# Two conditioned layers with attention, convolution and pooling mixers and feed-forward blocks

A Trainium2 kernel in raw Bass, and a series of changes to it. Each change is traced through the code, then its result is given.

The kernel runs two conditioned layers over 512 tokens: the first mixes by attention with context and by convolution, the second by window pooling, and each ends in a feed-forward block. Weights stream through two buffers, `w_raw[:, 0, :]` and `w_raw[:, 1, :]`; the scalar engine writes a high part to `w_hi`, the vector engine writes the remainder to `w_lo`, and `product` combines them in three matmuls. For the first mixer the tensor, scalar and vector engines walk the same list `MIX`, whose units include slot matmuls ("mm"), evacuations ("ev"), weight splits ("sp"), head tiles and attention steps. Hand-written semaphores order the engines: `w_loaded`, `w_hi_done` and `w_split` carry a weight slot forward, `mm_done` and `evac` guard the PSUM pairs, and `t_ready` and `t_read` guard the shared bank `pT`. GpSimd sums the conditioning products, and the sync engine issues most loads.

## The inputs

The reference program's inputs, by name, type and shape:

~~~text
x: float32 [1, 512, 1024]
c: float32 [1, 1024]
ctx: float32 [1, 256, 1024]
c_ctx: float32 [1024]
ada_w: float32 [2, 1024, 6144]
ada_b: float32 [2, 6144]
mix_norm: float32 [2, 1024]
ffn_norm: float32 [2, 1024]
even_w_in: float32 [1, 1024, 2560]
even_q_gain: float32 [1, 128]
even_k_gain: float32 [1, 128]
even_conv_w: float32 [1, 3, 512]
even_w_out: float32 [1, 1024, 1024]
odd_pool_w: float32 [1, 4, 256, 256]
odd_pool_scale: float32 [1, 1024]
ffn_w_up: float32 [2, 1024, 5632]
ffn_conv_w: float32 [2, 3, 2816]
ffn_conv_b: float32 [2, 2816]
ffn_w_down: float32 [2, 2816, 1024]
~~~

## The kernel

This version passes the check below. Parts that the changes do not touch are left out, as marked.

~~~python
import numpy as np
import concourse.bass as bass
from concourse import mybir
from contextlib import ExitStack
from typing import NamedTuple
P = 128
D, SEQ, CTX = 1024, 512, 256
KT = D // P
TT = SEQ // P
HQ, HKV, HD = 4, 2, 128
KEYS = CTX + SEQ
JT = KEYS // P
FF = 2816
FT = FF // P
PARTS = [(0, 8), (8, 8), (16, 6)]
WINDOWS = (2, 4, 8, 16)
PAD = 8
EPS = 1e-6
GRID_W = 64
THETA = 10000.0
W_IN_COLS = [0, 512, 768, 256, 1536, 2048, 1024, 1792, 2304, 1280]
OUT0 = 10
FFN_SLOTS = FT + 4 * len(PARTS)
FFN_N = [OUT0 + 4, OUT0 + 4 + FFN_SLOTS + 1]
POOL_N = OUT0 + 4 + FFN_SLOTS
N_SLOTS = FFN_N[1] + FFN_SLOTS
ADA_SLOTS = 8
ADA_RING = 3
W_BEFORE = [2, 3]
C_C, C_CC, C_ADAB, C_MIXN, C_FFNN, C_POOL, C_QG, C_KG, C_ECW = 0, 8, 16, 112, 128, 144, 152, 153, 154
C_ROWS = [128, 38, 88, 88]
SH1, SC1, G1, SH2, SC2, G2 = range(0, 48, 8)
def c_fcw(layer, tap):
    return 256 + 128 * layer + tap * FT
def c_fcb(layer):
    return 256 + 128 * layer + 3 * FT
def last_gen(n):
    if n == 0:
        return 6
    if n == 1:
        return 8
    return n + 8 if n < POOL_N else n + 11
def mixer_schedule():
# ... lines 44 to 49 left out
            attention.setdefault(t0 + 2 * q + 2, []).insert(0, ("pn", h, q))
        for j in range(JT):
            attention.setdefault(t0 + 9 + j, []).extend([("tr", h, j)] + ([("pv", h, j - 1)] if j else []))
        attention.setdefault(t0 + 15, []).extend([("pv", h, JT - 1), ("o", h)])
    head_tiles = {
        1: {2: [("st", 0)], 3: [("st", 1)], 5: [("rot", 0)], 6: [("rot", 1), ("qf", 0)], 7: [("qf", 1)]},
        2: {0: [("st", 2), ("st", 3)], 1: [("st", 4), ("qf", 2)], 3: [("rot", 3)], 4: [("rot", 4), ("qf", 3)],
            5: [("qf", 4)]},
        4: {0: [("st", 5)], 1: [("st", 6)], 5: [("rot", 5)], 6: [("rot", 6), ("qf", 5)], 7: [("qf", 6)]}}
    ada_steps = {(2, 0): 0, (3, 4): 1, (5, 0): 2, (6, 4): 3, (8, 0): 4, (9, 4): 5, (11, 4): 6, (13, 0): 7}
    conv = {5: ("cvc", 0), 6: ("cvb", 0), 8: ("cvc", 1), 9: ("cvb", 1)}
    for n in range(OUT0 + 4):
        for k in range(8):
            s.extend(attention.get(8 * (n - 3) + k, []))
            s.append(("mm", n, k))
            s.extend(head_tiles.get(n, {}).get(k, []))
            if (n, k) in ada_steps:
                s.append(("ada", ada_steps[n, k]))
            if n and k % 2 == 0:
                s.append(("sp", n + 1, k // 2))
        s.append(("ev", n))
        if n in conv:
            s.append(conv[n])
    return s
MIX = mixer_schedule()
T_USE = {u: i for i, u in enumerate(u for u in MIX if u[0] in ("ada", "tr") or u[0] in ("st", "rot") and u[1] >= 5)}
T_FFN0 = len(T_USE)
T_OUT = T_FFN0 + 12
T_READY = {u: i for i, u in enumerate(u for u in T_USE if u[0] != "ada")}
AUX_USE = {u: i + 2 for i, u in enumerate(u for u in MIX if u[0] in ("st", "rot") and u[1] < 5)}
AUX_NORM = [1, 2 + len(AUX_USE), 3 + len(AUX_USE), 4 + len(AUX_USE)]
SC_USE = {u: i for i, u in enumerate(u for u in MIX if u[0] == "sc")}
ROTS = [u for u in MIX if u[0] == "rot"]
ADA0 = 8
ADA1 = 12
BY_POOL = (6, 7)
POOL_ORDER = BY_POOL + tuple(range(6))
# ... lines 87 to 93 left out
START = [("tokens", 0), ("tokens", 1), ("ada", 0), ("tokens", 2), ("ada", 1), ("tokens", 3), ("ada", 2),
         ("tokens", 4), ("tokens", 5), ("ada", 3), ("ada", 4), ("ada", 5), ("ada", 6), ("ada", 7)]
def slot_at(n0, i=0, u=0):
    g0 = last_gen(n0)
    return Slot(n0 + u + 2 * i, (n0 + u) % 2, (n0 + u) // 2 + i, g0 + u + 2 * i, (g0 + u) % 2, (g0 + u) // 2 + i)
def build(nc, x, c, ctx, c_ctx, ada_w, ada_b, mix_norm, ffn_norm, w_in, q_gain, k_gain, conv_w, w_out,
          pool_w, pool_scale, w_up, fconv_w, fconv_b, w_down, ident_d, perm_d, rope_d, edge_counts_d, out):
    f32, f32r = mybir.dt.float32, mybir.dt.float32r
    ALU, ACT, AX = mybir.AluOpType, mybir.ActivationFunctionType, mybir.AxisListType
    with ExitStack() as stack:
        def sb(name, shape, dt=f32):
            return stack.enter_context(nc.sbuf_tensor(name, shape, dt))
        def sem(name):
            return stack.enter_context(nc.semaphore(name))
# ... lines 108 to 110 left out
        QK = HQ * SEQ + HKV * KEYS
# ... lines 112 to 142 left out
        WP = SEQ + 2 * PAD
# ... lines 144 to 149 left out
        pair = [stack.enter_context(nc.psum_tensor(f"pair{i}", [P, 2, SEQ], f32)) for i in range(2)]
        pS = stack.enter_context(nc.psum_tensor("pS", [P, 2, SEQ], f32))
        pT = stack.enter_context(nc.psum_tensor("pT", [P, SEQ], f32))
        pO = stack.enter_context(nc.psum_tensor("pO", [P, SEQ], f32))
# ... lines 154 to 156 left out
        x_loaded = [sem(f"x_loaded{i}") for i in range(3)]
        w_loaded = [sem(f"w_loaded{i}") for i in range(2)]
        ada_loaded = [sem(f"ada_loaded{i}") for i in range(2)]
        count_loaded = sem("count_loaded")
        rows_zero, set_up = sem("rows_zero"), sem("set_up")
        mm_done = sem("mm_done")
        evac = [sem(f"evac{i}") for i in range(2)]
        ada_mm = sem("ada_mm")
        w_hi_done, w_split = sem("w_hi_done"), sem("w_split")
        w_quarter = sem("w_quarter")
        t_ready, t_read = sem("t_ready"), sem("t_read")
        aux_ready = sem("aux_ready")
        aux_read = [sem(f"aux_read{i}") for i in range(3)]
        prod_done = sem("prod_done")
        acc_done = sem("acc_done")
        ada_ready = sem("ada_ready")
        ada3_loaded, row_copied, ada_cols = sem("ada3_loaded"), sem("row_copied"), sem("ada_cols")
        silu_done, mods_done, gains_done = sem("silu_done"), sem("mods_done"), sem("gains_done")
        ctx_ss, ctx_std, ctx_scaled = sem("ctx_ss"), sem("ctx_std"), sem("ctx_scaled")
        ctxa_full, ctxa_half, ctxa_ready = sem("ctxa_full"), sem("ctxa_half"), sem("ctxa_ready")
        sq_ready, ss_added = sem("sq_ready"), sem("ss_added")
        n_ready, a_half, a_ready = sem("n_ready"), sem("a_half"), sem("a_ready")
        pad_ready, pool_full = sem("pad_ready"), sem("pool_full")
        win_seq, win_summed = sem("win_seq"), sem("win_summed")
        qsq_ready, qn_ready, q_full, q_half, q_done = (
            sem("qsq_ready"), sem("qn_ready"), sem("q_full"), sem("q_half"), sem("q_done"))
        v_half = sem("v_half")
        s_ready, s_max, s_read, p_ready = sem("s_ready"), sem("s_max"), sem("s_read"), sem("p_ready")
        pt_half, pv_done, o_half, o_read = sem("pt_half"), sem("pv_done"), sem("o_half"), sem("o_read")
        cc_ready, y_half, cv_ready = sem("cc_ready"), sem("y_half"), sem("cv_ready")
# ... lines 187 to 191 left out
        def aux_wait(eng, u):
            if u >= 3:
                eng.wait_ge(aux_read[u % 3], u // 3)
# ... lines 195 to 197 left out
        def bank_evacuated(g):
            return evac[g % 2], 2 * (g // 2)
        def pairs(eng, trips, body, unroll=False):
            if unroll:
                for i in range(trips):
                    body(i)
            else:
                with eng.Fori(0, trips) as i:
                    body(i)
        def bank_done(s, v):
            return evac[s.gr], 2 * s.gh + v + 1
        def apad(k):
            return apads[k % 2 + (2 if k in BY_POOL else 0)]
        def pooled(k):
            return sq[:, k % 2, :] if k in BY_POOL else gp[:, k % 2, 1:1 + SEQ]
# ... lines 213 to 223 left out
        def edges(row):
            return row.rearrange("p (a t) -> p a t", t=8)[:, 0:SEQ // 8:SEQ // 8 - 1, :]
        def q_raw(i):
            return tmp[:, 2 * (i % 3), :] if i < 5 else tbl[:, 2, :] if i == 5 else cb[:, 0, :]
        def q_sq(i):
            return tmp[:, 2 * (i % 3) + 1, :] if i < 5 else tbl[:, 3, :] if i == 5 else cb[:, 1, :]
        def q_view(t, i):
            if i not in (2, 3, 4):
                h = i if i < 2 else i - 3
                return t[:, h * SEQ:(h + 1) * SEQ]
            keys = t[:, HQ * SEQ:].rearrange("p (h t) -> p h t", h=HKV)
            return keys[:, :, 0:CTX] if i == 2 else keys[:, i - 3, CTX:KEYS]
        def q_src(i):
            return q_raw(i).rearrange("p (h t) -> p h t", h=HKV) if i == 2 else q_raw(i)
        def stat_bank(unit):
            return aux[AUX_USE[unit] % 3] if unit in AUX_USE else pT[:, :]
        def stat_ready(unit):
            return (aux_ready, AUX_USE[unit] + 1) if unit in AUX_USE else (t_ready, T_READY[unit] + 1)
        def stat_read(unit):
            if unit in AUX_USE:
                u = AUX_USE[unit]
                return aux_read[u % 3], u // 3 + 1
            return t_read, T_USE[unit] + 1
        final_tiles = tmp[:, 2:6, :]
        FINAL_N = N_SLOTS - 4
        block = stack.enter_context(nc.Block())
        @block.sync
        def _(sp):
            sp.dma_start(ident[:], ident_d).then_inc(const_loaded, 16)
            sp.wait_ge(rows_zero, 1)
            stage_rows = acc[:, 0, :].rearrange("p (a b) -> p a b", a=4)
            def rows(t, r, src):
                n = src.shape[0]
                sp.dma_start(stage_rows[r:r + n, t, :], src).then_inc(rows_loaded, 16)
                return r + n
            r = rows(0, 0, c.rearrange("a (k p) -> (a k) p", p=P))
# ... lines 260 to 268 left out
                r = rows(2 + l, 0, fconv_w[l].rearrange("t (k p) -> (t k) p", p=P))
                rows(2 + l, r, fconv_b[l:l + 1].rearrange("a (k p) -> (a k) p", p=P))
            ada_v = ada_w[0].rearrange("(k p) n -> p k n", p=P)
            def load(r, src):
                nk = src.shape[1]
                for k in (0, nk // 2):
                    sp.dma_start(w_raw[:, r, k * 256:(k + nk // 2) * 256].rearrange("p (k n) -> p k n", n=256),
                                 src[:, k:k + nk // 2, :]).then_inc(w_loaded[r], 16)
            for kind, i in START:
                if (kind, i) == ("ada", 4):
                    sp.wait_ge(set_up, 1)
                    sp.dma_start(perm, perm_d).then_inc(rope_loaded, 16)
                    sp.dma_start(tbl[:, 0:2, :], rope_d.rearrange("p (a t) -> p a t", a=2)).then_inc(rope_loaded, 16)
                if kind == "tokens":
                    if i >= 3:
                        sp.wait_ge(mm_done, i - 2)
                    src = x[0, i * P:(i + 1) * P, :] if i < TT else ctx[0, (i - TT) * P:(i - TT + 1) * P, :]
                    sp.dma_start(stage[:, i % 3, :], src).then_inc(x_loaded[i % 3], 16)
                else:
                    if i >= ADA_RING:
                        sp.wait_ge(ada_mm, i - ADA_RING + 1)
                    for k in (0, 2):
                        sp.dma_start(ada_slot[i % ADA_RING][:, k * 512:(k + 2) * 512]
                                     .rearrange("p (k n) -> p k n", n=512),
                                     ada_v[:, i % 2 * 4 + k:i % 2 * 4 + k + 2, i // 2 * 512:(i // 2 + 1) * 512])\
                            .then_inc(ada_slot_loaded[i % ADA_RING], 16)
            in_v = w_in[0].rearrange("(k p) n -> p k n", p=P)
            out_v = w_out[0].rearrange("(k p) n -> p k n", p=P)
            for n in range(OUT0 + 4):
                if n < 2:
                    sp.wait_ge(ada_mm, 6 + n)
                else:
                    sp.wait_ge(w_split, n - 1)
                src = in_v[:, :, W_IN_COLS[n]:W_IN_COLS[n] + 256] if n < OUT0 else \
                    out_v[:, :, (n - OUT0) * 256:(n - OUT0 + 1) * 256]
                load(n % 2, src)
            for l in range(2):
# ... lines 306 to 308 left out
                for j0, nk in PARTS:
                    def up(i):
                        for u in range(2):
                            s = slot_at(n0, i, u)
                            sp.wait_ge(w_split, s.n - 1)
                            for g in range(2):
                                sp.dma_start(w_raw[:, s.r, :].rearrange("p (k g n) -> p k g n", k=KT, g=2)[:, :, g, :],
                                             up_v[:, :, g, j0 + 2 * i + u, :]).then_inc(w_loaded[s.r], 16)
                    pairs(sp, nk // 2, up)
                    n0 += nk
                    def down(i):
                        for u in range(2):
                            s = slot_at(n0, i, u)
                            sp.wait_ge(w_split, s.n - 1)
                            load(s.r, down_v[:, j0:j0 + nk, 2 * i + u, :])
                    pairs(sp, 2, down)
                    n0 += 4
                if l == 0:
                    sp.wait_ge(w_split, POOL_N - 1)
                    load(POOL_N % 2, pool_w[0].rearrange("g (t p) n -> p (g t) n", p=P))
                    sp.dma_start(tbl_flat[:, 3 * WP:3 * WP + 16 * len(WINDOWS)], edge_counts_d)\
                        .then_inc(count_loaded, 16)
            out_v2 = out[0].rearrange("(b p) (m n) -> p m b n", p=P, n=P)
            for m in range(KT):
                sp.wait_ge(t_read, T_OUT + m + 1)
                sp.dma_start(out_v2[:, m], tmp[:, m % 2, :].rearrange("p (b n) -> p b n", b=TT))\
                    .then_inc(out_sent[m % 2], 16)
            for i in range(2):
                sp.wait_ge(out_sent[i], 16 * KT // 2)
        @block.gpsimd
        def _(pool):
            src0 = ada_w[0].rearrange("(k p) (b n) -> p k b n", p=P, n=512)
            src1 = ada_w[1].rearrange("(k p) (b n) -> p k b n", p=P, n=512)
            def chunk(src, col_block, q):
                pool.dma_start(ada_raw[:, q % 2, :].rearrange("p (k n) -> p k n", k=2),
                               src[:, 2 * q:2 * q + 2, col_block, :]).then_inc(ada_loaded[q % 2], 16)
            def ada_sum(b, src, col_block, next_src, next_block, first=False):
                for q in range(4):
                    w = ada_raw[:, q % 2, :].rearrange("p (k n) -> p k n", k=2)
                    pool.wait_ge(ada_loaded[q % 2], 32 * b + 16 * (q // 2 + 1))
                    nc.gpsimd.tensor_tensor(w, w, silu_c[:, 2 * q:2 * q + 2].unsqueeze(2).to_broadcast([P, 2, SEQ]),
                                            ALU.mult).then_inc(prod_done, 1)
                    pool.wait_ge(prod_done, 4 * b + q + 1)
                    if q == 0:
                        if first:
                            pool.wait_ge(mods_done, 1)
                        else:
                            pool.wait_ge(ada_ready, b)
                        nc.gpsimd.tensor_tensor(acc[:, 0, :], w[:, 0], w[:, 1], ALU.add).then_inc(acc_done, 1)
                    else:
                        for kk in range(2):
                            pool.wait_ge(acc_done, 7 * b + 2 * q - 1 + kk)
                            nc.gpsimd.tensor_tensor(acc[:, 0, :], acc[:, 0, :], w[:, kk], ALU.add)\
                                .then_inc(acc_done, 1)
                    if q < 2 or next_src is not None:
                        pool.wait_ge(acc_done, 7 * b + 2 * q + 1)
                        if q < 2:
                            chunk(src, col_block, q + 2)
                        else:
                            chunk(next_src, next_block, q - 2)
            pool.wait_ge(ada_mm, 8)
            chunk(src0, 4, 0)
            chunk(src0, 4, 1)
            ada_sum(0, src0, 4, src0, 5, first=True)
            with pool.Fori(0, ADA0 - 2) as i:
                ada_sum(i + 1, src0, i + 5, src0, i + 6)
            ada_sum(ADA0 - 1, src0, ADA0 + 3, src1, 0)
            with pool.Fori(0, ADA1 - 1) as i:
                ada_sum(i + ADA0, src1, i, src1, i + 1)
            ada_sum(ADA0 + ADA1 - 1, src1, ADA1 - 1, None, None)
            pool.wait_ge(ada_ready, ADA0 + ADA1)
            steps = [0]
            def link(ins, last):
                if last:
                    ins.then_inc(win_summed, 1)
                else:
                    steps[0] += 1
                    ins.then_inc(win_seq, 1)
                    pool.wait_ge(win_seq, steps[0])
            for i, k in enumerate(BY_POOL):
                pool.wait_ge(pad_ready, i + 1)
                if i:
                    pool.wait_ge(win_summed, i)
                window_sum(k, nc.gpsimd, pool_win, link)
        @block.tensor
        def _(pe):
            def product(dst, lh, ll, rh, rl, start, stop):
                nc.tensor.matmul(dst, lh, rh, start=start, stop=False)
                nc.tensor.matmul(dst, lh, rl, start=False, stop=False)
                return nc.tensor.matmul(dst, ll, rh, start=False, stop=stop)
            def stat(u, rhs):
                aux_wait(pe, u)
                nc.tensor.matmul(aux[u % 3], ones[:], rhs, start=True, stop=True).then_inc(aux_ready, 1)
            def step(s, idx, k, nk, rhs_h, rhs_l, ready=None):
                if idx == 0:
                    pe.wait_ge(w_split, s.n + 1)
                    pe.wait_ge(evac[s.gr], 2 * s.gh)
                if ready is not None:
# ... lines 407 to 419 left out
            def token_tile(i):
                pe.wait_ge(x_loaded[i % 3], 16 * (i // 3 + 1))
                if i >= TT:
                    pe.wait_ge(ctx_scaled, i - TT + 1)
                if i >= 2:
                    pe.wait_ge(*bank_evacuated(i))
                for kt in range(KT):
                    ins = nc.tensor.transpose(pair[i % 2][:, kt // 4, kt % 4 * P:(kt % 4 + 1) * P],
                                              stage[:, i % 3, kt * P:(kt + 1) * P], ident[:])
                ins.then_inc(mm_done, 1)
# ... lines 430 to 442 left out
            def ada_row_columns(b):
                pe.wait_ge(row_copied, b + 1)
                if b == 0:
                    pe.wait_ge(aux_read[0], 1)
                for i in range(4):
                    at = 2 * (4 * b + i)
                    ins = nc.tensor.transpose(aux[0][:, at:at + 2], acc[0:2, b % 2, i * P:(i + 1) * P],
                                              ident[0:2, 0:2])
                ins.then_inc(ada_cols, 1)
# ... lines 452 to 503 left out
            def ada_reduce(b, use):
                pe.wait_ge(acc_done, 7 * b + 7)
                if isinstance(use, int) and use == 0:
                    pe.wait_ge(mods_done, 1)
                else:
                    pe.wait_ge(t_read, use)
                for i in range(4):
                    ins = nc.tensor.matmul(pT[:, i:i + 1], acc[:, 0, i * P:(i + 1) * P], ones[:, 0:1],
                                           start=True, stop=True)
                ins.then_inc(ada_ready, 1)
# ... lines 514 to 572 left out
            def out_transposes(m):
                pe.wait_ge(*bank_done(slot_at(FINAL_N + m // 2), m % 2))
                pe.wait_ge(t_read, T_OUT + m)
                for b in range(TT):
                    ins = nc.tensor.transpose(pT[:, b * P:(b + 1) * P],
                                              final_tiles[:, m % 4, b * P:(b + 1) * P], ident[:])
                ins.then_inc(t_ready, 1)
            for l in range(2):
# ... lines 581 to 583 left out
                    def up(i):
                        for u in range(2):
                            for k in range(KT):
                                step(slot_at(n0, i, u), k, k, KT, a_hi[:, k, :], a_lo[:, k, :],
                                     (a_ready, norm * KT + k + 1) if part == 0 and u == 0 else None)
                                if l == 0 and u == 1 and k == 4:
                                    ada_reduce(ADA0 + j0 // 2 + i, T_FFN0 + j0 // 2 + i)
# ... lines 591 to 594 left out
                    def down(i):
                        for u in range(2):
                            for k in range(nk):
                                step(slot_at(n0, i, u), k, k, nk, h_hi[:, k, :], h_lo[:, k, :],
                                     (h_ready, q0 + k + 1) if u == 0 else None)
                                if l == 0 and part == 2 and k == 4 and 2 * i + u == 3:
                                    ada_reduce(ADA0 + ADA1 - 1, T_OUT - 1)
                                if last and k == 3 and 2 * i + u > 0:
                                    for v in range(2):
                                        out_transposes(2 * (2 * i + u - 1) + v)
                    pairs(pe, 2, down, unroll=part == 2)
                    n0 += 4
                if l == 0:
                    pe.wait_ge(ss_added, 3 * KT)
                    stat(AUX_NORM[2], ss)
                    pe.wait_ge(w_split, POOL_N + 1)
                    r = POOL_N % 2
                    for t in range(4):
                        g = POOL_N + 8 + t
                        pe.wait_ge(*bank_evacuated(g))
                        for kk in range(2):
                            k = 2 * t + kk
                            pe.wait_ge(a_ready, 2 * KT + k + 1)
                            for m in range(2):
                                at = k * 256 + m * P
                                ins = product(pair[g % 2][:, m, :], w_hi[:, r, at:at + P], w_lo[:, r, at:at + P],
                                              a_hi[:, k, :], a_lo[:, k, :], kk == 0, kk == 1)
                        ins.then_inc(mm_done, 1)
                    pe.wait_ge(ss_added, 4 * KT)
                    stat(AUX_NORM[3], ss)
            for m in (6, 7):
                out_transposes(m)
        @block.scalar
        def _(act):
            def hi_of_slot(s):
                act.wait_ge(w_loaded[s.r], 32 * (W_BEFORE[s.r] + s.half + 2))
                act.wait_ge(mm_done, s.g + 1)
                nc.scalar.activation(w_hi[:, s.r, :], w_raw[:, s.r, :], ACT.Copy).then_inc(w_hi_done, 1)
            def hi_of_first(n):
                act.wait_ge(w_loaded[n], 32 * (W_BEFORE[n] + 1))
                nc.scalar.activation(w_hi[:, n, :], w_raw[:, n, :], ACT.Copy).then_inc(w_hi_done, 1)
            def hi_quarter(n, c):
                if c == 0:
                    act.wait_ge(w_loaded[n % 2], 32 * (W_BEFORE[n % 2] + n // 2 + 1))
                    act.wait_ge(mm_done, last_gen(n - 2) + 1)
                part = slice(c * 512, (c + 1) * 512)
                nc.scalar.activation(w_hi[:, n % 2, part], w_raw[:, n % 2, part], ACT.Copy)\
                    .then_inc(w_hi_done if c == 3 else w_quarter, 1)
            def square(norm, k, final):
                act.wait_ge(*final)
                f = norm * KT + k
                if f >= 2:
                    act.wait_ge(ss_added, f - 1)
                nc.scalar.activation(sq[:, k % 2, :], xT[:, k, :], ACT.Square).then_inc(sq_ready, 1)
            def norm_std(norm):
                u = AUX_NORM[norm]
                act.wait_ge(aux_ready, u + 1)
                nc.scalar.activation(rstd, aux[u % 3], ACT.Sqrt, bias=eps[:, 0:1], scale=1.0 / D)\
                    .then_inc(aux_read[u % 3], 1)
            def norm_tiles(norm, shift, ks):
                for k in ks:
                    act.wait_ge(n_ready, norm * KT + k + 1)
                    nc.scalar.activation(a_hi[:, k, :], nt[:, k % 2, :], ACT.Identity,
                                         bias=shift[:, k:k + 1]).then_inc(a_half, 1)
            act.wait_ge(aux_ready, 1)
            nc.scalar.activation(col[:, :], aux[0], ACT.Copy).then_inc(aux_read[0], 1)
            act.wait_ge(aux_read[0], 1)
            nc.scalar.activation(silu_c[:, :], col[:, 0:16], ACT.Silu).then_inc(silu_done, 1)
            def tokens_out(i, dst):
                act.wait_ge(mm_done, i + 1)
                nc.scalar.activation(dst, pair[i % 2][:, 0, :].rearrange("p (k t) -> p k t", k=4), ACT.Copy)\
                    .then_inc(evac[i % 2], 1)
            def copy_rows(b):
                act.wait_ge(ada_mm, 2 * b + 2)
                if b >= 2:
                    act.wait_ge(ada_cols, b - 1)
                nc.scalar.activation(acc[0:2, b % 2, :], ada_row_bank[b % 2][0:2, :], ACT.Copy)\
                    .then_inc(row_copied, 1)
            for i in range(TT):
                tokens_out(i, xT[:, 0:4, i * P:(i + 1) * P])
            copy_rows(0)
            act.wait_ge(set_up, 1)
            for i in range(2):
                act.wait_ge(x_loaded[(TT + i) % 3], 32)
# ... lines 679 to 698 left out
            for k in range(KT):
                act.wait_ge(ctxa_full, k + 1)
                nc.scalar.activation(ctxa_hi[:, k, :], ctx_t[k // 4][:, k % 4, :], ACT.Copy).then_inc(ctxa_half, 1)
            def q_evac(i, g, b, n):
                act.wait_ge(mm_done, g + 1)
                if i >= 5:
                    act.wait_ge(ctxa_ready, KT)
                elif i >= 3:
                    act.wait_ge(q_done, i - 2)
                nc.scalar.activation(q_sq(i), pair[g % 2][:, b, :], ACT.Square).then_inc(qsq_ready, 1)
                nc.scalar.activation(q_raw(i), pair[g % 2][:, b, :], ACT.Copy).then_inc(evac[g % 2], n)
            def evac_in(n):
                s = slot_at(n)
                if n in (0, 3):
                    i = 0 if n == 0 else 5
                    q_evac(i, s.g, 0, 1)
                    q_evac(i + 1, s.g, 1, 1)
                elif n == 2:
                    for g, b, j in ((9, 0, 2), (9, 1, 4), (10, 0, 0)):
                        act.wait_ge(mm_done, g + 1)
                        nc.scalar.activation(v_hi[:, j:j + 2, :],
                                             pair[g % 2][:, b, :].rearrange("p (a n) -> p a n", a=2), ACT.Copy)\
                            .then_inc(v_half, 1)
                elif n == 1:
                    q_evac(2, 8, 0, 2)
                    q_evac(3, 7, 0, 1)
                    q_evac(4, 7, 1, 1)
                elif n in (4, 7):
                    act.wait_ge(mm_done, s.g + 1)
                    if n == 4:
                        act.wait_ge(q_done, 7)
                    for v in range(2):
                        nc.scalar.activation(tbl[:, 2 + v, :], pair[s.gr][:, v, :], ACT.Copy).then_inc(evac[s.gr], 1)
                elif n >= OUT0:
                    for v in range(2):
                        square(1, 2 * (n - OUT0) + v, bank_done(s, v))
            for unit in MIX:
                kind = unit[0]
                if kind == "ev":
                    evac_in(unit[1])
                elif kind == "sp":
                    hi_quarter(unit[1], unit[2])
                elif kind == "st":
                    act.wait_ge(*stat_ready(unit))
                    nc.scalar.activation(q_sq(unit[1]), stat_bank(unit), ACT.Sqrt, bias=eps[:, 0:1],
                                         scale=1.0 / HD).then_inc(stat_read(unit)[0], 1)
                elif kind == "qf":
                    i = unit[1]
                    act.wait_ge(q_full, i + 1)
                    nc.scalar.activation(q_view(qk_hi, i), q_src(i), ACT.Copy).then_inc(q_half, 1)
                elif kind == "sc":
                    _, h, q = unit
# ... lines 751 to 756 left out
                elif kind == "tr":
                    _, h, j = unit
                    act.wait_ge(t_ready, T_READY[unit] + 1)
                    if h * JT + j >= 2:
                        act.wait_ge(pv_done, h * JT + j - 1)
                    nc.scalar.activation(h_hi[:, 8 + j % 2, :], pT[:, :], ACT.Copy).then_inc(pt_half, 1)
                elif kind == "o":
                    h = unit[1]
                    act.wait_ge(pv_done, JT * (h + 1))
                    nc.scalar.activation(h_hi[:, h, :], pO[:, :], ACT.Copy).then_inc(o_half, 1)
                elif kind == "cvc":
                    s = slot_at(5 + 3 * unit[1])
# ... lines 769 to 781 left out
            def pad_row(i):
                k = POOL_ORDER[i]
                act.wait_ge(n_ready, 2 * KT + i + 1)
                if k in range(2, BY_POOL[0]):
                    act.wait_ge(pool_full, k - 1)
                nc.scalar.activation(apad(k)[:, PAD:PAD + SEQ], nt[:, i % 2, :], ACT.Identity,
                                     bias=mod[:, 1, SH1 + k:SH1 + k + 1]).then_inc(pad_ready, 1)
            for l in range(2):
# ... lines 790 to 816 left out
                    def out_copy(m):
                        act.wait_ge(t_ready, len(T_READY) + m + 1)
                        if m >= 2:
                            act.wait_ge(out_sent[m % 2], 16 * (m // 2))
                        nc.scalar.activation(tmp[:, m % 2, :], pT[:, :], ACT.Copy).then_inc(t_read, 1)
# ... lines 822 to 834 left out
                if l == 0:
# ... lines 836 to 839 left out
                    for k in range(KT):
                        act.wait_ge(pool_full, k + 1)
                        nc.scalar.activation(a_hi[:, k, :], pooled(k), ACT.Copy).then_inc(a_half, 1)
                        if k + 4 < KT:
                            pad_row(k + 4)
# ... lines 845 to 849 left out
        def _(dve):
            steps = [0]
            def chain(ins):
                steps[0] += 1
                ins.then_inc(dve_seq, 1)
                dve.wait_ge(dve_seq, steps[0])
            def lo(dst, full, hi):
                return nc.vector.tensor_tensor(dst, full, hi.bitcast(f32), ALU.subtract)
            def lo_of_slot(n, r):
                dve.wait_ge(w_hi_done, n + 1)
                lo(w_lo[:, r, :], w_raw[:, r, :], w_hi[:, r, :]).then_inc(w_split, 1)
            def lo_quarter(n, c):
                part = slice(c * 512, (c + 1) * 512)
                if c == 3:
                    dve.wait_ge(w_hi_done, n + 1)
                else:
                    dve.wait_ge(w_quarter, 3 * (n - 2) + c + 1)
                ins = lo(w_lo[:, n % 2, part], w_raw[:, n % 2, part], w_hi[:, n % 2, part])
                if c == 3:
                    ins.then_inc(w_split, 1)
            def lo_next(s):
                lo_of_slot(s.n + 2, s.r)
            def residual(dst, s, v, factor, old):
                if v == 0:
                    dve.wait_ge(mm_done, s.g + 1)
                nc.vector.scalar_tensor_tensor(out=dst, in0=pair[s.gr][:, v, :], scalar=factor, in1=old,
                                               op0=ALU.mult, op1=ALU.add).then_inc(evac[s.gr], 1)
            def add_square(norm, k):
                f = norm * KT + k
                dve.wait_ge(sq_ready, f + 1)
                if k == 0:
                    nc.vector.tensor_copy(ss, sq[:, 0, :]).then_inc(ss_added, 1)
                else:
                    dve.wait_ge(ss_added, f)
                    nc.vector.tensor_tensor(ss, ss, sq[:, k % 2, :], ALU.add).then_inc(ss_added, 1)
            def rms_inverse(norm):
                u = AUX_NORM[norm]
                dve.wait_ge(aux_read[u % 3], u // 3 + 1)
                chain(nc.vector.reciprocal(rstd, rstd))
            def scaled(norm, k):
                if k >= 2:
                    dve.wait_ge(a_ready, norm * KT + k - 1)
                nc.vector.scalar_tensor_tensor(out=nt[:, k % 2, :], in0=xT[:, k, :], scalar=gain[:, norm, k:k + 1],
                                               in1=rstd, op0=ALU.mult, op1=ALU.mult).then_inc(n_ready, 1)
            def normed_lo(norm, k, shift):
                dve.wait_ge(a_half, norm * KT + k + 1)
                nc.vector.scalar_tensor_tensor(out=a_lo[:, k, :], in0=nt[:, k % 2, :], scalar=shift[:, k:k + 1],
                                               in1=a_hi[:, k, :].bitcast(f32), op0=ALU.add, op1=ALU.subtract)\
                    .then_inc(a_ready, 1)
            def norm_tiles(norm, shift, between):
                if norm:
                    rms_inverse(norm)
                for k in range(KT + 1):
                    if k < KT:
                        scaled(norm, k)
                    if k:
                        normed_lo(norm, k - 1, shift)
                    if k == 4:
                        between()
            def gain_of(dst, scale_at, layer, gain_col):
                chain(nc.vector.scalar_tensor_tensor(out=dst, in0=mod[:, layer, scale_at:scale_at + 8], scalar=1.0,
                                                     in1=col[:, gain_col:gain_col + 8], op0=ALU.add, op1=ALU.mult))
            def ada_columns(b, dst, bias):
                dve.wait_ge(ada_ready, b + 1)
                nc.vector.tensor_tensor(dst, pT[:, 0:4], bias, ALU.add).then_inc(t_read, 1)
            nc.vector.memset(acc[:, 0, :], 0.0).then_inc(rows_zero, 1)
            nc.vector.memset(ones[:, :], 1.0)
            nc.vector.memset(gp[:, :, :], 0.0)
            nc.vector.memset(eps[:, :], EPS).then_inc(set_up, 1)
            def tokens_out(i, dst):
                dve.wait_ge(mm_done, i + 1)
                dve.wait_ge(*half_evacuated(i))
                nc.vector.tensor_copy(dst, pair[i % 2][:, 1, :].rearrange("p (k t) -> p k t", k=4))\
                    .then_inc(evac[i % 2], 1)
            def half_evacuated(g):
                return evac[g % 2], 2 * (g // 2) + 1
# ... lines 926 to 929 left out
            for i in range(2):
                t = stage[:, (TT + i) % 3, :]
                nc.vector.tensor_scalar(t, t, cstat[:, 2 + i:3 + i], None, ALU.mult).then_inc(ctx_scaled, 1)
            for i in range(2):
                tokens_out(TT + i, ctx_t[1][:, :, i * P:(i + 1) * P])
# ... lines 935 to 937 left out
            lo_of_slot(0, 0)
            dve.wait_ge(ada_cols, 4)
            nc.vector.tensor_tensor(mod[:, 0, 0:16], aux[0][:, 0:32:2], col[:, C_ADAB:C_ADAB + 16], ALU.add)
            nc.vector.tensor_tensor(modc[:, :], aux[0][:, 1:32:2], col[:, C_ADAB:C_ADAB + 16], ALU.add)\
                .then_inc(mods_done, 1)
            dve.wait_ge(mods_done, 1)
            gain_of(gain[:, 0, :], SC1, 0, C_MIXN)
            chain(nc.vector.scalar_tensor_tensor(out=gainc[:, :], in0=modc[:, 8:16], scalar=1.0,
                                                 in1=col[:, C_MIXN:C_MIXN + 8], op0=ALU.add, op1=ALU.mult))
            norm_tiles(0, mod[:, 0, SH1:SH1 + 8], lambda: lo_of_slot(1, 1))
            for k in range(KT + 1):
                if k < KT:
                    t = ctx_t[k // 4][:, k % 4, :]
                    nc.vector.tensor_scalar(t, t, gainc[:, k:k + 1], modc[:, k:k + 1], ALU.mult, ALU.add)\
                        .then_inc(ctxa_full, 1)
                if k:
                    dve.wait_ge(ctxa_half, k)
                    lo(ctxa_lo[:, k - 1, :], ctx_t[(k - 1) // 4][:, (k - 1) % 4, :], ctxa_hi[:, k - 1, :])\
                        .then_inc(ctxa_ready, 1)
            def evac_in(n):
                s = slot_at(n)
                if n == 2:
                    for i, (g, b, j, inc) in enumerate(((9, 0, 2, 1), (9, 1, 4, 1), (10, 0, 0, 2))):
                        dve.wait_ge(v_half, i + 1)
                        lo(v_lo[:, j:j + 2, :], pair[g % 2][:, b, :].rearrange("p (a n) -> p a n", a=2),
                           v_hi[:, j:j + 2, :]).then_inc(evac[g % 2], inc)
                elif n in (5, 8):
                    before = slot_at(n - 1)
                    dve.wait_ge(mm_done, s.g + 1)
                    for v in range(2):
                        dve.wait_ge(*bank_done(before, v))
                        nc.vector.tensor_tensor(gp[:, v, 1:1 + SEQ], pair[s.gr][:, v, :], tbl[:, 2 + v, :], ALU.mult)\
                            .then_inc(evac[s.gr], 1)
                elif n in (6, 9):
                    dve.wait_ge(mm_done, s.g + 1)
                    for v in range(2):
                        nc.vector.tensor_tensor(cb[:, v, :], cb[:, v, :], pair[s.gr][:, v, :], ALU.mult)\
                            .then_inc(evac[s.gr], 1)
                elif n >= OUT0:
                    for v in range(2):
                        m = 2 * (n - OUT0) + v
                        residual(xT[:, m, :], s, v, mod[:, 0, G1 + m:G1 + m + 1], xT[:, m, :])
                    for v in range(2):
                        add_square(1, 2 * (n - OUT0) + v)
            for unit in MIX:
                kind = unit[0]
                if kind == "ada":
                    at = 16 + 4 * unit[1]
                    ada_columns(unit[1], mod[:, 0, at:at + 4], col[:, C_ADAB + at:C_ADAB + at + 4])
                elif kind == "ev":
                    evac_in(unit[1])
                elif kind == "sp":
                    lo_quarter(unit[1], unit[2])
                elif kind == "st":
                    i = unit[1]
                    dve.wait_ge(*stat_read(unit))
                    chain(nc.vector.reciprocal(q_sq(i), q_sq(i)))
                    g = C_KG if i in (2, 3, 4) else C_QG
                    nc.vector.scalar_tensor_tensor(out=q_raw(i), in0=q_raw(i), scalar=col[:, g:g + 1], in1=q_sq(i),
                                                   op0=ALU.mult, op1=ALU.mult)\
                        .then_inc(q_full if i == 2 else qn_ready, 1)
                elif kind == "rot":
# ... lines 1000 to 1005 left out
                elif kind == "qf":
                    i = unit[1]
                    dve.wait_ge(q_half, i + 1)
                    lo(q_view(qk_lo, i), q_src(i), q_view(qk_hi, i)).then_inc(q_done, 1)
                elif kind == "sc":
                    q = unit[2]
# ... lines 1012 to 1021 left out
                elif kind == "tr":
                    _, h, j = unit
                    dve.wait_ge(pt_half, h * JT + j + 1)
                    lo(h_lo[:, 8 + j % 2, :], pT[:, :], h_hi[:, 8 + j % 2, :]).then_inc(t_read, 1)
                elif kind == "o":
                    h = unit[1]
# ... lines 1028 to 1058 left out
            def pool_scaled(i):
                k = POOL_ORDER[i]
                if i >= 2:
                    dve.wait_ge(pad_ready, i - 1)
                nc.vector.scalar_tensor_tensor(out=nt[:, i % 2, :], in0=xT[:, k, :], scalar=gain[:, 2, k:k + 1],
                                               in1=rstd, op0=ALU.mult, op1=ALU.mult).then_inc(n_ready, 1)
            def pooled_lo(k):
                dve.wait_ge(a_half, 2 * KT + k + 1)
                lo(a_lo[:, k, :], pooled(k), a_hi[:, k, :]).then_inc(a_ready, 1)
# ... lines 1068 to 1151 left out
_INS = ["x", "c", "ctx", "c_ctx", "ada_w", "ada_b", "mix_norm", "ffn_norm", "even_w_in", "even_q_gain",
        "even_k_gain", "even_conv_w", "even_w_out", "odd_pool_w", "odd_pool_scale", "ffn_w_up", "ffn_conv_w",
        "ffn_conv_b", "ffn_w_down"]
def shape_constants():
# ... lines 1156 to 1168 left out
    return {"ident": ident, "perm": perm, "rope": rope, "edge_counts": np.ascontiguousarray(np.tile(inv, (P, 1)))}
def kernel(**inputs):
# ... lines 1171 to 1177 left out
    for name, a in given.items():
        a = np.ascontiguousarray(a)
        arrays[f"in_{name}_dram"] = a
        args.append(nc.dram_tensor(f"in_{name}_dram", a.shape, _mybir.dt.from_np(a.dtype), kind="ExternalInput").ap())
    args.append(nc.dram_tensor("out_0_dram", (1, SEQ, D), _mybir.dt.float32, kind="ExternalOutput").ap())
# ... lines 1183 to 1186 left out
~~~

## The check

Each version is built for the chip and then run in the instruction-level simulator with its race detector on. The run must end, and the outputs must be finite and agree with the reference within bounds. A version can fail by a data race (a PSUM bank conflict among them), a semaphore race, a deadlock, NaN or inf, wrong values, a read of memory that it has not written, or a refusal by the build. The simulator fills memory that was never written with NaN and refuses most reads of bytes that still belong to an earlier tile.

## Change 1, to the kernel above

~~~diff
--- before.py
+++ after.py
@@ -56,18 +56,18 @@
         2: {0: [("st", 2), ("st", 3)], 1: [("st", 4), ("qf", 2)], 3: [("rot", 3)], 4: [("rot", 4), ("qf", 3)],
             5: [("qf", 4)]},
         4: {0: [("st", 5)], 1: [("st", 6)], 5: [("rot", 5)], 6: [("rot", 6), ("qf", 5)], 7: [("qf", 6)]}}
-    ada_steps = {(2, 0): 0, (3, 4): 1, (5, 0): 2, (6, 4): 3, (8, 0): 4, (9, 4): 5, (11, 4): 6, (13, 0): 7}
+    ada_slots = {3: 0, 4: 1, 6: 2, 7: 3, 9: 4, 10: 5, 12: 6, 13: 7}
     conv = {5: ("cvc", 0), 6: ("cvb", 0), 8: ("cvc", 1), 9: ("cvb", 1)}
     for n in range(OUT0 + 4):
         for k in range(8):
             s.extend(attention.get(8 * (n - 3) + k, []))
             s.append(("mm", n, k))
             s.extend(head_tiles.get(n, {}).get(k, []))
-            if (n, k) in ada_steps:
-                s.append(("ada", ada_steps[n, k]))
-            if n and k % 2 == 0:
-                s.append(("sp", n + 1, k // 2))
+            if k == 4 and n in ada_slots:
+                s.append(("ada", ada_slots[n]))
         s.append(("ev", n))
+        if n < OUT0 + 3:
+            s.append(("sp", n + 2))
         if n in conv:
             s.append(conv[n])
     return s
@@ -163,7 +163,6 @@
         evac = [sem(f"evac{i}") for i in range(2)]
         ada_mm = sem("ada_mm")
         w_hi_done, w_split = sem("w_hi_done"), sem("w_split")
-        w_quarter = sem("w_quarter")
         t_ready, t_read = sem("t_ready"), sem("t_read")
         aux_ready = sem("aux_ready")
         aux_read = [sem(f"aux_read{i}") for i in range(3)]
@@ -275,10 +274,6 @@
                     sp.dma_start(w_raw[:, r, k * 256:(k + nk // 2) * 256].rearrange("p (k n) -> p k n", n=256),
                                  src[:, k:k + nk // 2, :]).then_inc(w_loaded[r], 16)
             for kind, i in START:
-                if (kind, i) == ("ada", 4):
-                    sp.wait_ge(set_up, 1)
-                    sp.dma_start(perm, perm_d).then_inc(rope_loaded, 16)
-                    sp.dma_start(tbl[:, 0:2, :], rope_d.rearrange("p (a t) -> p a t", a=2)).then_inc(rope_loaded, 16)
                 if kind == "tokens":
                     if i >= 3:
                         sp.wait_ge(mm_done, i - 2)
@@ -292,6 +287,9 @@
                                      .rearrange("p (k n) -> p k n", n=512),
                                      ada_v[:, i % 2 * 4 + k:i % 2 * 4 + k + 2, i // 2 * 512:(i // 2 + 1) * 512])\
                             .then_inc(ada_slot_loaded[i % ADA_RING], 16)
+            sp.wait_ge(set_up, 1)
+            sp.dma_start(perm, perm_d).then_inc(rope_loaded, 16)
+            sp.dma_start(tbl[:, 0:2, :], rope_d.rearrange("p (a t) -> p a t", a=2)).then_inc(rope_loaded, 16)
             in_v = w_in[0].rearrange("(k p) n -> p k n", p=P)
             out_v = w_out[0].rearrange("(k p) n -> p k n", p=P)
             for n in range(OUT0 + 4):
@@ -633,13 +631,6 @@
             def hi_of_first(n):
                 act.wait_ge(w_loaded[n], 32 * (W_BEFORE[n] + 1))
                 nc.scalar.activation(w_hi[:, n, :], w_raw[:, n, :], ACT.Copy).then_inc(w_hi_done, 1)
-            def hi_quarter(n, c):
-                if c == 0:
-                    act.wait_ge(w_loaded[n % 2], 32 * (W_BEFORE[n % 2] + n // 2 + 1))
-                    act.wait_ge(mm_done, last_gen(n - 2) + 1)
-                part = slice(c * 512, (c + 1) * 512)
-                nc.scalar.activation(w_hi[:, n % 2, part], w_raw[:, n % 2, part], ACT.Copy)\
-                    .then_inc(w_hi_done if c == 3 else w_quarter, 1)
             def square(norm, k, final):
                 act.wait_ge(*final)
                 f = norm * KT + k
@@ -737,7 +728,7 @@
                 if kind == "ev":
                     evac_in(unit[1])
                 elif kind == "sp":
-                    hi_quarter(unit[1], unit[2])
+                    hi_of_slot(slot_at(unit[1] - 2))
                 elif kind == "st":
                     act.wait_ge(*stat_ready(unit))
                     nc.scalar.activation(q_sq(unit[1]), stat_bank(unit), ACT.Sqrt, bias=eps[:, 0:1],
@@ -858,15 +849,6 @@
             def lo_of_slot(n, r):
                 dve.wait_ge(w_hi_done, n + 1)
                 lo(w_lo[:, r, :], w_raw[:, r, :], w_hi[:, r, :]).then_inc(w_split, 1)
-            def lo_quarter(n, c):
-                part = slice(c * 512, (c + 1) * 512)
-                if c == 3:
-                    dve.wait_ge(w_hi_done, n + 1)
-                else:
-                    dve.wait_ge(w_quarter, 3 * (n - 2) + c + 1)
-                ins = lo(w_lo[:, n % 2, part], w_raw[:, n % 2, part], w_hi[:, n % 2, part])
-                if c == 3:
-                    ins.then_inc(w_split, 1)
             def lo_next(s):
                 lo_of_slot(s.n + 2, s.r)
             def residual(dst, s, v, factor, old):
@@ -987,7 +969,7 @@
                 elif kind == "ev":
                     evac_in(unit[1])
                 elif kind == "sp":
-                    lo_quarter(unit[1], unit[2])
+                    lo_of_slot(unit[1], unit[1] % 2)
                 elif kind == "st":
                     i = unit[1]
                     dve.wait_ge(*stat_read(unit))
~~~

The schedule now splits each of its weight slots whole after the "ev" unit of the slot two before, moves the "ada" steps to new positions, and issues the `perm` and `tbl` loads after the `START` loop. Two things are to be checked: whether the `t_ready` and `t_read` counts still follow the order in which `pT` is used, and whether `w_hi_done` and `w_split` still rise once per slot without a circular wait.

`T_USE` enumerates `MIX` itself, so moving the eight "ada" steps renumbers the uses of `pT` to match, and `T_READY` counts the uses that are not "ada", whose own order the change keeps. `ada_reduce(b, use)` waits for `t_read` at `use`, or for `mods_done` at use 0, before it writes. Its reader `ada_columns` waits for `ada_ready` at `b + 1` and adds one to `t_read`; the "tr" reader adds one too. A count of `use` therefore means that all earlier uses are read. There are still eight steps, so `T_FFN0` and `T_OUT` keep their values.

("sp", n + 2) follows ("ev", n) for n = 0 to 12, so slots 2 to 14 each occur once. For slot 2 the scalar engine waits for `w_loaded[0]` at 32 * (2 + 0 + 2) = 128 and `mm_done` at 7, then raises `w_hi_done` to 3; `lo_of_slot` raises `w_split` to 3. Slot n's load needs `w_split` at n - 1, and its overwrite needs slot n - 2's matmuls. Both stand earlier in `MIX`, so no circle forms. The moved loads now follow the `START` waits on `mm_done` and `ada_mm`; their own wait is on `set_up`, raised by a memset with no wait ahead.

Verdict: it passes the check.

Result: the version passed the check.

## Change 2, to the kernel above

~~~diff
--- before.py
+++ after.py
@@ -987,7 +987,7 @@
                 elif kind == "ev":
                     evac_in(unit[1])
                 elif kind == "sp":
-                    lo_quarter(unit[1], unit[2])
+                    lo_of_slot(unit[1], unit[1] % 2)
                 elif kind == "st":
                     i = unit[1]
                     dve.wait_ge(*stat_read(unit))
~~~

The vector engine's handler for "sp" units now calls `lo_of_slot` on the whole slot in place of `lo_quarter`, while the scalar engine keeps `hi_quarter`. Two things are to be checked: whether the vector engine's wait on `w_hi_done` at each "sp" unit holds back nothing that the scalar engine needs before its fourth quarter, and whether `w_split` rises exactly once per slot.

`lo_of_slot` begins with `dve.wait_ge(w_hi_done, n + 1)`, so at ("sp", 2, 0), placed at n = 1, k = 0, the vector engine asks for 3. Slots 0 and 1 supply 2 through `hi_of_first`. `hi_quarter` raises `w_hi_done` only for `c == 3`; its first three quarters raise `w_quarter`. The fourth is ("sp", 2, 3), at k = 6, and the schedule puts ("rot", 1) and ("qf", 0) ahead of it.

At ("qf", 0) the scalar engine waits for `q_full` at 1. The tile it copies, `q_raw(0)`, is normalised by the vector engine's ("st", 0) at k = 2, which raises `qn_ready`; the printed `q_full` increment is ("st", 2), at n = 2. Both lie behind the blocked unit. The vector engine waits for the fourth quarter, the scalar engine cannot issue it before `q_full`, and `q_full` needs the vector engine: a deadlock.

`w_split` would also rise four times per slot, once per call. That fault is not met, because the first call never gets past its wait.

Verdict: it deadlocks.

Result: the version deadlocked.

~~~text
DeadlockException: Deadlock detected!
simulate(): machine quiescent with 23 timeline(s) still parked — deadlock:
  core 0 I-113: parked on SemWait { wait: SyncWait { sync_type: semaphore, id: 118, ant_name: Some("w_split"), wait_mode: sem_ge_imm, wait_value: Some(3), wait_reg: None }, receive_overhead_ns: 0 }
  core 0 I-1201: parked on SemWait { wait: SyncWait { sync_type: semaphore, id: 151, ant_name: Some("qn_ready"), wait_mode: sem_ge_imm, wait_value: Some(1), wait_reg: None }, receive_overhead_ns: 12 }
  core 0 I-4211: parked on SemWait { wait: SyncWait { sync_type: semaphore, id: 152, ant_name: Some("q_full"), wait_mode: sem_ge_imm, wait_value: Some(1), wait_reg: None }, receive_overhead_ns: 8 }
[cut]
~~~

## Change 3, on top of change 1

~~~diff
--- before.py
+++ after.py
@@ -878,7 +878,7 @@
                 nc.vector.scalar_tensor_tensor(out=a_lo[:, k, :], in0=nt[:, k % 2, :], scalar=shift[:, k:k + 1],
                                                in1=a_hi[:, k, :].bitcast(f32), op0=ALU.add, op1=ALU.subtract)\
                     .then_inc(a_ready, 1)
-            def norm_tiles(norm, shift, between):
+            def norm_tiles(norm, shift, between=None):
                 if norm:
                     rms_inverse(norm)
                 for k in range(KT + 1):
@@ -886,7 +886,7 @@
                         scaled(norm, k)
                     if k:
                         normed_lo(norm, k - 1, shift)
-                    if k == 4:
+                    if k == 4 and between is not None:
                         between()
             def gain_of(dst, scale_at, layer, gain_col):
                 chain(nc.vector.scalar_tensor_tensor(out=dst, in0=mod[:, layer, scale_at:scale_at + 8], scalar=1.0,
@@ -926,7 +926,7 @@
             gain_of(gain[:, 0, :], SC1, 0, C_MIXN)
             chain(nc.vector.scalar_tensor_tensor(out=gainc[:, :], in0=modc[:, 8:16], scalar=1.0,
                                                  in1=col[:, C_MIXN:C_MIXN + 8], op0=ALU.add, op1=ALU.mult))
-            norm_tiles(0, mod[:, 0, SH1:SH1 + 8], lambda: lo_of_slot(1, 1))
+            norm_tiles(0, mod[:, 0, SH1:SH1 + 8])
             for k in range(KT + 1):
                 if k < KT:
                     t = ctx_t[k // 4][:, k % 4, :]
~~~

The `between` argument of the vector engine's `norm_tiles` becomes optional, and the first call no longer passes the lambda that runs `lo_of_slot(1, 1)`. Two things are to be checked: whether `w_lo[:, 1, :]` is written for slot 1 before the tensor engine reads it, and whether `w_split` still reaches every count that `step` and the sync engine's loads wait for.

Before `MIX` the vector engine split slot 0 with `lo_of_slot(0, 0)` and slot 1 with the lambda that `norm_tiles` ran at k == 4. The call now passes nothing, `between` is `None`, and the subtraction into `w_lo[:, 1, :]` for slot 1 is gone. The next split is ("sp", 2) after ("ev", 0): `lo_of_slot(2, 0)`, which writes `w_lo[:, 0, :]`.

`w_split` is a bare count. Slot 0 makes it 1 and slot 2 makes it 2. For slot 1, `step` waits for `s.n + 1` = 2, so the split of slot 2 satisfies it. `product` then uses the low weights in `nc.tensor.matmul(dst, ll, rh, start=False, stop=stop)`, and `w_lo[:, 1, :]` has no written bytes; its first write would be ("sp", 3), after ("ev", 1). The tensor engine reads memory never written; a chip would multiply by stale bytes.

The count also stays one short: after ("sp", 14) it is 14, while `step` for slot 14 asks for 15, which the split of slot 15 by `lo_next` in the first feed-forward block supplies; only a slot with no later split would be left waiting. Such a wait stands many slots after the bad read, so the read is met first.

Verdict: it reads memory that it has not written, or goes out of bounds.

Result: the version read memory that it had not written, or went out of bounds.

~~~text
RuntimeError: Attempt to read data for sbuf tensor w_lo (id: 17) accessed memory that's uninitialized
~~~
